# A change to a kernel

A Trainium2 kernel in raw Bass. Each change is traced through the code before it is run; then its result is given, and at the end why.

## The inputs

From the reference program:

~~~python
D_MODEL = 1024
BATCH = 1
SEQ = 1024
DEPTH = 2
DEC_BATCH = 1
DEC_SEQ = 64
PAST_LEN = 2048
CHUNK = 64
N_EVEN = (DEPTH + 1) // 2
N_ODD = DEPTH // 2
PLE_DIM = 256
D_A = D_MODEL // 2
CONV_W = 3
H_F = 8
HD_F = 64
D_F = H_F * HD_F
D_MIX = D_A + D_F
IN_COLS = 3 * D_A + 3 * D_F + H_F
IN_SPLITS = (D_A, 2 * D_A, 3 * D_A, 3 * D_A + D_F, 3 * D_A + 2 * D_F, 3 * D_A + 3 * D_F)
QBLK = 128
HD_R = 64
H_R = D_MODEL // HD_R
LORA_W = 64
LORA_A = 64
LORA_G = 128
D_FF = -(-8 * D_MODEL // (3 * 256)) * 256
NORM_EPS = 1e-6
GN_EPS = 64e-5
L2_EPS = 1e-12
NEG_INF = -1e30
RWKV_NAMES = ('r_mu', 'r_w_r', 'r_w_k', 'r_w_v', 'r_w_o', 'r_w0', 'r_w1', 'r_w2', 'r_a0', 'r_a1', 'r_a2',
              'r_g1', 'r_g2', 'r_k_k', 'r_k_a', 'r_r_k', 'r_ln_w', 'r_ln_b')
kernel_name = 'hybrid_conv_fox_rwkv7_stream_step'
~~~

The reference program's inputs, by name, type and shape:

~~~text
x_prompt: float32 [1, 1024, 1024]
x_sample: float32 [1, 64, 1024]
p_prompt: float32 [2, 1, 1024, 256]
p_sample: float32 [2, 1, 64, 256]
cache_k: float32 [1, 1, 2048, 8, 64]
cache_v: float32 [1, 1, 2048, 8, 64]
cache_logf: float32 [1, 1, 2048, 8]
state_conv: float32 [1, 1, 2, 512]
state_shift: float32 [1, 1, 1024]
state_wkv: float32 [1, 1, 16, 64, 64]
mix_norm_pre: float32 [2, 1024]
mix_norm_post: float32 [2, 1024]
ffn_norm_pre: float32 [2, 1024]
ffn_norm_post: float32 [2, 1024]
e_w_in: float32 [1, 1024, 3080]
e_b_f: float32 [1, 8]
e_conv_w: float32 [1, 3, 512]
e_w_out: float32 [1, 1024, 1024]
r_mu: float32 [1, 6, 1024]
r_w_r: float32 [1, 1024, 1024]
r_w_k: float32 [1, 1024, 1024]
r_w_v: float32 [1, 1024, 1024]
r_w_o: float32 [1, 1024, 1024]
r_w0: float32 [1, 1024]
r_w1: float32 [1, 1024, 64]
r_w2: float32 [1, 64, 1024]
r_a0: float32 [1, 1024]
r_a1: float32 [1, 1024, 64]
r_a2: float32 [1, 64, 1024]
r_g1: float32 [1, 1024, 128]
r_g2: float32 [1, 128, 1024]
r_k_k: float32 [1, 1024]
r_k_a: float32 [1, 1024]
r_r_k: float32 [1, 16, 64]
r_ln_w: float32 [1, 1024]
r_ln_b: float32 [1, 1024]
f_w_gate: float32 [2, 1024, 2816]
f_w_up: float32 [2, 1024, 2816]
f_w_down: float32 [2, 2816, 1024]
ple_norm: float32 [2, 1024]
ple_gate: float32 [2, 1024, 1024]
ple_proj: float32 [2, 256, 1024]
~~~

## The kernel

This version passes the check below. Parts that the changes do not touch are left out, as marked.

~~~python
from contextlib import ExitStack, contextmanager
import numpy as np
import concourse.bass as bass
from concourse import mybir
F32 = mybir.dt.float32
F32R = mybir.dt.float32r
BF16 = mybir.dt.bfloat16
U8 = mybir.dt.uint8
ALU = mybir.AluOpType
ACT = mybir.ActivationFunctionType
AX_X = mybir.AxisListType.X
P = 128
# ... lines 13 to 18 left out
T = S0 + DEC
# ... lines 20 to 30 left out
HR = 16
NPAIR = HR // 2
# ... lines 33 to 46 left out
FIRST_HALF = [sum(qb < 4 for qb, _, _ in ROWS), sum(f == 0 for f, _, _ in COLS)]
# ... lines 48 to 53 left out
assert sum(DOWN) == HALF
# ... lines 55 to 68 left out
        self.engine, self.n, self.per, self.i = engine, {}, {}, None
    def val(self, name, off=0):
        base = self.n.get(name, 0) + off
        if self.per.get(name):
            return self.i * self.per[name] + base
        return base
# ... lines 75 to 81 left out
        before = dict(self.n)
# ... lines 83 to 103 left out
def build_trunk(nc, I, O, stop=99):
    ctx = ExitStack()
    with ctx:
# ... lines 107 to 117 left out
        A = sb("A", [P, KT, T])
        B = sb("B", [P, NF, T])
        W = sb("W", [P, SLOTS, WCOLS])
        TM = sb("TM", [P, 4, T])
# ... lines 122 to 181 left out
        key2 = [A[:, 0, :], A[:, 1, :]]
# ... lines 183 to 186 left out
        def part(cols):
            nonlocal o_
            o_ += NPAIR * cols
            return Bf[:, o_ - NPAIR * cols:o_].rearrange("p (a n) -> p a n", a=NPAIR)
# ... lines 191 to 194 left out
        for _ in range(2):
            BK.append(part(P))
            UV.append(part(P))
            BKUV.append(Bf[:, o_ - 2 * NPAIR * P:o_].rearrange("p (j a n) -> p a j n", j=2, a=NPAIR))
        P1 = part(C)
        assert o_ <= NF * T
        ST, MT, Y = (Tf[:, NPAIR * C * j:NPAIR * C * (j + 1)].rearrange("p (a n) -> p a n", a=NPAIR)
# ... lines 202 to 205 left out
        eLC = sb("eLC", [P, NPAIR, NCHUNK + 1])
        def pieces(p, j=0):
            return sum(PIECES[:p]) + j
        def groups(p, j=0):
            return sum(GROUPS[:p]) + j
        def halves(p, f=0):
            return sum(HALVES[:p]) + f
# ... lines 213 to 222 left out
        def c3(ap):
            return ap.rearrange("p (c n) -> p c n", c=NCH)
        def pset(s):
            return ps[:, NCH * s:NCH * s + NCH, 0:CH]
        d_cum = scratch("d_cum", [HF, SEQ])
        d_cums = scratch("d_cums", [HF, NALL])
        d_x = {n: scratch(f"d_{n}", [NPAIR, P, T]) for n in
               ("w", "a", "g", "r", "k", "sum")}
        d_h = scratch("d_h", [P, KT, T])
        d_y = scratch("d_y", [P, KT, T])
        d_bk = scratch("d_bk", [NPAIR, P, (NCHUNK + 1) * P])
        d_ar = scratch("d_ar", [NPAIR, P, (NCHUNK + 1) * P])
        d_v = scratch("d_v", [NPAIR, P, (NCHUNK + 1) * C])
        names = ["setup", "held", "x_in", "mm_done", "read0", "read1", "w_used", "wl_ready", "xh_ready", "xl_ready", "h_out", "h_in", "sq_ready", "sq_used", "rs_ready", "h_sums",
# ... lines 237 to 240 left out
                 "b_out", "key_scaled", "sum_out", "pair_done", "rn_used", "k_used", "k_scale", "vh_ready", "key_rn", "l_in0", "l_in1", "gn_in0", "gn_in1", "mean_in", "gn_used", "shift_in", "conv_out",
                 "zi0", "zi1", "z_dup", "g_done", "g_ready", "m_init", "tok_done", "tok_read", "n_done", "n_ready", "mt_ready", "a_done", "a_ready", "u_done", "u_ready", "st_done", "oo_done", "oo_read", "st_read", "m_ready", "y_done", "y_ready",
                 "z_done", "m_first", "c_in", "st_ready", "state_in", "state_out",                  "y_out0", "y_out1", "y_in", "mid_ready", "mid_hi", "mid_split", "dve_p", "act_p", "gn_ready"]
        S = {n: sem(n) for n in names}
# ... lines 245 to 321 left out
        def _(pe):
# ... lines 323 to 325 left out
            def unit(chunks, xs, cols=P, rows=P, ws=None):
                s, mm, rd = t.unit()
                pe.wait_ge(S[f"read{s}"], t.val(f"read{s}", -1))
                n, total = 0, sum(chunks)
# ... lines 330 to 344 left out
            def split_unit(xh, xl, cols=P, arriving=False, chunks=(KT,), mids=False):
                s, mm, rd = t.unit()
                pe.wait_ge(S[f"read{s}"], t.val(f"read{s}", -1))
                k0, total = 0, sum(chunks)
# ... lines 349 to 691 left out
            for pair in range(NPAIR):
                pe.wait_ge(S["key_sq"], pair + 1)
                sums(k("pair"), TM[:, 1, :])
                if pair + 1 < NPAIR:
# ... lines 696 to 874 left out
            for i in range(NPAIR):
                if i + 1 < NPAIR:
# ... lines 877 to 879 left out
            pe.wait_ge(S["gn_ready"], NPAIR)
# ... lines 881 to 883 left out
        def _(act):
# ... lines 885 to 891 left out
            def root(scale=1.0 / D, e=0):
                s, mm, rd = t.unit()
                act.wait_ge(S["mm_done"], mm)
                nc.scalar.activation(c3(TM[:, 3, :]), pset(s), ACT.Ln, scale=scale,
# ... lines 896 to 898 left out
            def copy_unit(dst, cols=P, func=ACT.Copy, **kw):
                s, mm, rd = t.unit()
                act.wait_ge(S["mm_done"], mm)
                nc.scalar.activation(c3(dst)[0:cols], pset(s)[0:cols], func, **kw).then_inc(S[f"read{s}"], 1)
                return s, rd
            def upper(src, dst):
                for j in range(KT):
                    act.wait_ge(S["normed"], t.up("normed"))
                    nc.scalar.activation(dst[j], src[j], ACT.Copy).then_inc(S["xh_ready"], 1)
            def upper_of_block():
                for j in range(KT):
                    nc.scalar.activation(Br[:, j, :], B[:, 8 + j, :], ACT.Copy).then_inc(S["xh_ready"], 1)
# ... lines 911 to 920 left out
            for tt in range(9):
# ... lines 922 to 924 left out
                nc.scalar.activation(Vt[0:n, tt, :], ps[0:n, NCH * s, :], ACT.Copy).then_inc(S[f"read{s}"], 1)
# ... lines 926 to 928 left out
            def turned_sums():
                act.wait_ge(S["ckt_done"], 1)
                whole = 8 + NBLK - 1
                nc.scalar.activation(CKT[:, 0:whole].rearrange("p k h -> p (k h)"), ps[:, 6, 0:HF * whole], ACT.Copy)
                nc.scalar.activation(CKT[0:C, whole], ps[0:C, 6, HF * whole:HF * whole + HF],
                                     ACT.Copy).then_inc(S["ckt_ready"], 1)
# ... lines 935 to 942 left out
            for c in range(NA):
# ... lines 944 to 949 left out
                nc.scalar.activation(c3(TM[:, 0, :]), pset(s), ACT.Copy).then_inc(S[f"read{s}"], 1)
                t.up("ax_ready")
                t.skip(2)
            def spread(p, f):
                act.wait_ge(S["mb_done"], halves(p, f) + 1)
                if p < NA:
                    if p:
                        act.wait_ge(S["x_ready"], 2 * groups(p - 1, len(COLS) if f else FIRST_HALF[1]))
                    nc.scalar.activation(MB[f], ps[:, 0:2, :], ACT.Copy).then_inc(S["mb_read"], 1)
                else:
                    act.wait_ge(S["x_ready"], 2 * (groups(p - 1) if p > NA else groups(p - 1, FIRST_HALF[1])))
                    nc.scalar.activation(MBS[p % 2], ps[:, 0, 0:P], ACT.Copy).then_inc(S["mb_read"], 1)
# ... lines 962 to 999 left out
            def output_tiles(count):
                log_and_exp()
                for j in range(count):
                    s, mm, rd = t.unit()
                    act.wait_ge(S["mm_done"], mm)
                    nc.scalar.activation(c3(A[:, j, :]), pset(s), ACT.Copy).then_inc(S[f"read{s}"], 1)
# ... lines 1006 to 1013 left out
            def channel_mixer(l):
# ... lines 1015 to 1019 left out
                def mid_tiles(i, j, at, first=False):
# ... lines 1021 to 1024 left out
                    nc.scalar.activation(c3(TM[:, j, :]), pset(s), ACT.Silu).then_inc(S[f"read{s}"], 1)
# ... lines 1026 to 1028 left out
                    nc.scalar.activation(hi, TM[:, j, :], ACT.Copy).then_inc(S["mid_hi"], 1)
                    t.up("mid_hi")
                for half in range(2):
# ... lines 1032 to 1038 left out
                    if half == 0:
                        for j in range(KT):
# ... lines 1041 to 1046 left out
                            nc.scalar.activation(c3(TM[:, j % 2, :]), pset(s), ACT.Copy).then_inc(S[f"read{s}"], 1)
# ... lines 1048 to 1057 left out
                with t.loop(KT // 2, mm_done=4, read0=2, read1=2, h_ready=2) as i:
                    for j in range(2):
# ... lines 1060 to 1062 left out
                        nc.scalar.activation(c3(TM[:, j, :]), pset(s), ACT.Sigmoid).then_inc(S[f"read{s}"], 1)
# ... lines 1064 to 1073 left out
            def mix(n, k0=0, k1=KT):
                for kt in range(k0, k1):
                    j = t.n.get("xn_tmp", 0) % 2
                    if t.some("xn_tmp", -1):
                        act.wait_ge(S["xn_ready"], t.val("xn_tmp", -1))
                    nc.scalar.activation(TM[:, j, :], A[:, kt, :], ACT.Copy,
                                         scale=mub[:, n, kt:kt + 1]).then_inc(S["xn_tmp"], 1)
                    t.up("xn_tmp")
            def stage_first(func, bias):
                for n in range(KT):
                    j = n % 4
                    s, mm, rd = t.unit()
                    act.wait_ge(S["mm_done"], mm)
                    if n >= 4:
                        t.up(f"xs{j}", 16)
                        act.wait_ge(S[f"xs{j}"], t.val(f"xs{j}"))
                    nc.scalar.activation(c3(B[:, 18 + j, :]), pset(s), func,
                                         bias=v1(bias, n)).then_inc(S[f"read{s}"], 1)
            def stage(func=ACT.Copy, bias=None):
                with t.loop(2, mm_done=4, read0=2, read1=2, xs0=16, xs1=16, xs2=16, xs3=16) as i:
                    for j in range(4):
                        s, mm, rd = t.unit()
                        act.wait_ge(S["mm_done"], mm)
                        act.wait_ge(S[f"xs{j}"], t.val(f"xs{j}"))
                        t.up(f"xs{j}", 16)
                        kw = dict(bias=vec[:, V[bias], bass.ds(i * 4 + j, 1)]) if bias else {}
                        nc.scalar.activation(c3(B[:, 18 + j, :]), pset(s), func, **kw).then_inc(S[f"read{s}"], 1)
            def staged(n, bufs):
                j = n % bufs
                s, mm, rd = t.unit()
                act.wait_ge(S["mm_done"], mm)
                act.wait_ge(S[f"xs{j}"], t.val(f"xs{j}"))
                t.up(f"xs{j}", 16)
                nc.scalar.activation(c3(B[:, 18 + j, :]), pset(s), ACT.Copy).then_inc(S[f"read{s}"], 1)
            def upper_mixed(b, kt):
                act.wait_ge(S["xn_ready"], t.val("xn_tmp", kt + 1 - KT))
                nc.scalar.activation(Hr[:, kt, :], B[:, 8 * b + kt, :], ACT.Copy).then_inc(S["xh_ready"], 1)
            def hidden(slot, rows, func):
                s, mm, rd = t.unit()
                act.wait_ge(S["mm_done"], mm)
                nc.scalar.activation(c3(B[:, slot, :])[0:rows], pset(s)[0:rows], func).then_inc(S[f"read{s}"], 1)
            def twin_hidden(q, func):
                if q:
                    act.wait_ge(S["hid_ready"], q)
                s, mm, rd = t.unit()
                act.wait_ge(S["mm_done"], mm)
                nc.scalar.activation(c3(B[:, 16, :]), pset(s), func).then_inc(S[f"read{s}"], 1)
                act.wait_ge(S[f"read{s}"], rd)
                nc.scalar.activation(TWIN[q], B[:, 16, :], ACT.Copy).then_inc(S["hid_hi"], 1)
            mix(1)
            mix(4)
            twin_hidden(0, ACT.Tanh)
            mix(5)
            twin_hidden(1, ACT.Copy)
            mix(0)
            act.wait_ge(S["hid_ready"], 2)
            hidden(16, P, ACT.Sigmoid)
            stage_first(ACT.Sigmoid, "w0")
            for j in range(4):
                t.up(f"xs{j}", 16)
            stage(ACT.Sigmoid, bias="a0")
            act.wait_ge(S["hs_out"], 16)
            for n in range(KT):
                staged(n, 4)
                upper_mixed(1, n)
            mix(2)
            for n in range(KT):
                staged(n, 2)
            for n in range(KT):
                upper_mixed(0, n)
            for n in range(KT):
                if n < 2:
                    mix(3, 4 * n, 4 * n + 4)
                staged(n, 2)
            for n in range(KT):
                upper_mixed(1, n)
            log_and_exp()
            act.wait_ge(S["xn_ready"], t.val("xn_tmp"))
            t.n["chunk"] = t.n["w0"] = t.n["w1"] = t.n["w2"] = t.n["w3"] = 0
            t.skip_chunks(CHUNKS[1] - 2 * KT)
            enter(t, "value")
            tmpK = DWf[:, 0:T]
# ... lines 1156 to 1162 stand in the diff
                nc.scalar.activation(TM[:, 1, :], key, ACT.Square).then_inc(S["key_sq"], 1)
                if pair:
                    act.wait_ge(S["k_used"], pair)
                nc.scalar.activation(tmpK, L["a"], ACT.Identity, scale=v1("ka", pair),
                                     bias=kab[:, pair:pair + 1]).then_inc(S["k_scale"], 1)
            def upper_value():
                slot, landed = t.chunk()
                act.wait_ge(S[f"w{slot}"], landed)
                nc.scalar.activation(wh_of(t), W[:, slot, 0:KT * P], ACT.Copy).then_inc(S["vh_ready"], 1)
            act.wait_ge(S["xs2"], 96)
            act.wait_ge(S["xs3"], 96)
            def value_tile(i):
                s, mm, rd = t.unit()
                act.wait_ge(S["mm_done"], mm)
                act.wait_ge(S[f"xs{i % 2}"], t.val(f"xs{i % 2}"))
                t.up(f"xs{i % 2}", 32)
                nc.scalar.activation(c3(B[:, 18 + i % 2, :]), pset(s), ACT.Copy).then_inc(S[f"read{s}"], 1)
            upper_value()
            upper_value()
            key_square(0)
            value_tile(0)
            for pair in range(NPAIR):
                L = Lb[pair % 2]
                s, mm, rd = t.unit()
                act.wait_ge(S["mm_done"], mm)
                if pair:
                    act.wait_ge(S["rn_used"], pair)
                nc.scalar.activation(c3(TM[:, 3, :]), pset(s), ACT.Ln, bias=eps[:, 2:3]).then_inc(S[f"read{s}"], 1)
                act.wait_ge(S[f"read{s}"], rd)
                nc.scalar.activation(TM[:, 3, :], TM[:, 3, :], ACT.Exp, scale=-0.5).then_inc(S["key_rn"], 1)
                act.wait_ge(S["dve_p"], t.up("dve_p"))
                if pair:
                    act.wait_ge(S["pair_done"], pair)
                nc.scalar.activation(expL, cumL, ACT.Exp, scale=-DECAY).then_inc(S["act_p"], 1)
                nc.scalar.activation(expnL, cumL, ACT.Exp, scale=DECAY).then_inc(S["act_p"], 1)
                act.wait_ge(S["act_p"], t.up("act_p"))
                t.up("act_p")
                for c0, n, o in ((P0, NCHUNK, 0), (S0, 1, NCHUNK)):
                    nc.scalar.activation(eLC[:, pair:pair + 1, o:o + n].rearrange("p a n -> p (a n)"),
                                         expL[:, c0 + C - 1:c0 + C * n:C], ACT.Copy)
                act.wait_ge(S["dve_p"], t.up("dve_p"))
                nc.scalar.activation(L["w"], L["w"], ACT.Exp, scale=-DECAY).then_inc(S["act_p"], 1)
                t.up("act_p")
                if pair + 2 < NPAIR:
                    upper_value()
                if pair + 1 < NPAIR:
                    key_square(pair + 1)
# ... lines 1210 to 1216 stand in the diff
                act.wait_ge(S["y_done"], t.up("y_done"))
                nc.scalar.activation(Y[:, 4 * g:4 * g + 4, :], half_of(g, 0), ACT.Copy).then_inc(S["y_ready"], 1)
            def turned_n(c, g):
                act.wait_ge(S["n_done"], t.up("n_done"))
                nc.scalar.activation(AB[c % 2][:, 4 * g:4 * g + 4, :], half_of(OUT_BANK, 256 * g), ACT.Copy).then_inc(S["n_ready"], 1)
            def token_major(c, g):
                act.wait_ge(S["tok_done"], t.up("tok_done"))
                for h in range(2):
                    nc.scalar.activation(BKUV[c % 2][:, 4 * g:4 * g + 4, :, C * h:C * h + C],
                                         ps[:, PREP_BANK + h, :].rearrange("p (a j n) -> p a j n", a=4, j=2),
                                         ACT.Copy).then_inc(S["tok_read"], 1)
            def from_state(g):
                act.wait_ge(S["a_done"], t.up("a_done"))
                nc.scalar.activation(P1[:, 4 * g:4 * g + 4, :], half_of(PU_BANK + g, 0), ACT.Copy).then_inc(S["a_ready"], 1)
            def solved(c, g):
                act.wait_ge(S["u_done"], t.up("u_done"))
                for h in range(2):
                    r = slice(C * h, C * h + C)
                    ins = nc.scalar.activation(UV[c % 2][r, 4 * g:4 * g + 4, r], half_of(PU_BANK + g, 0)[r], ACT.Copy)
                ins.then_inc(S["u_ready"], 1)
            def outputs(g, at):
                act.wait_ge(S["oo_done"], t.up("oo_done"))
                cols = slice(at, at + C) if isinstance(at, int) else bass.ds(at, C)
                nc.scalar.activation(A[:, 4 * g:4 * g + 4, cols], half_of(OUT_BANK, 256 * g), ACT.Copy).then_inc(S["oo_read"], 1)
            def chunk(c, at, prepare=True):
                n = c + 1
                take_y(0)
                turned_n(n, 1)
                from_state(0)
                take_y(1)
                from_state(1)
                take_y(0)
                solved(c, 0)
                take_y(1)
                solved(c, 1)
                token_major(n, 0)
                take_y(0)
                outputs(0, at)
                take_y(1)
                token_major(n, 1)
                take_y(0)
                outputs(1, at)
                take_y(1)
                take_y(0)
                take_y(1)
                if prepare:
                    turned_n(c + 2, 0)
            act.wait_ge(S["st_ready"], 1)
            act.sem_inc(S["oo_read"], 1)
            for g in range(2):
                turned_n(0, g)
            for g in range(2):
                token_major(0, g)
            for l in range(NL):
                for g in range(2):
                    take_y(g)
            turned_n(1, 0)
            for c in range(NCHUNK):
                chunk(c, P0 + C * c, prepare=c + 2 <= NCHUNK)
            for g in range(2):
                from_state(g)
            for g in range(2):
                solved(NCHUNK, g)
            for g in range(2):
                outputs(g, S0)
            def mean(i):
                t.unit()
            mean(0)
            for i in range(NPAIR):
                if i + 1 < NPAIR:
                    mean(i + 1)
                if i == 0:
                    act.wait_ge(S["state_out"], 1)
                act.wait_ge(S["mean_in"], i + 1)
                if i:
                    act.wait_ge(S["mm_done"], mm)
                nc.scalar.activation(TM[:, 1, :], B[:, 6 + i % 2, :], ACT.Square).then_inc(S["dev_sq"], 1)
                s, mm, rd = t.unit()
                act.wait_ge(S["mm_done"], mm)
                if i:
                    act.wait_ge(S["gn_used"], i)
                nc.scalar.activation(c3(TM[:, 2, :]), pset(s), ACT.Ln, scale=1.0 / C,
# ... lines 1299 to 1301 left out
            act.wait_ge(S["gn_ready"], NPAIR)
# ... lines 1303 to 1305 left out
        def _(dve):
# ... lines 1307 to 1402 left out
            nc.vector.tensor_scalar(c3(B[0:HF, 15, :]), pset(s)[0:HF], bf[:, 0:1], None,
# ... lines 1404 to 1430 left out
            for c in range(NA):
# ... lines 1432 to 1440 left out
                nc.vector.tensor_tensor(c3(TM[:, 1, :]), pset(s), c3(TM[:, 0, :]), ALU.mult).then_inc(S[f"read{s}"], 1)
# ... lines 1442 to 1457 left out
                nc.vector.tensor_tensor(c3(B[:, 8 + c, :]), pset(s), c3(TM[:, 2, :]), ALU.mult).then_inc(S[f"read{s}"], 1)
# ... lines 1459 to 1525 left out
            def channel_mixer(l):
# ... lines 1527 to 1532 left out
                def mid_tile(i, j, at, last=False):
# ... lines 1534 to 1543 left out
                    nc.vector.tensor_tensor(c3(TM[:, j, :]), pset(s), c3(TM[:, j, :]), ALU.mult).then_inc(S[f"read{s}"], 1)
# ... lines 1545 to 1550 left out
                for half in range(2):
# ... lines 1552 to 1560 left out
                    for m in range(KT):
# ... lines 1562 to 1568 left out
                        if half:
# ... lines 1570 to 1572 left out
                            nc.vector.tensor_tensor(c3(A[:, m, :]), pset(s), c3(A[:, m, :]), ALU.add).then_inc(S[f"read{s}"], 1)
# ... lines 1574 to 1580 left out
                def ple_tiles(i, last):
                    for j in range(2):
# ... lines 1583 to 1589 left out
                        nc.vector.tensor_tensor(c3(TM[:, j, :]), pset(s), c3(TM[:, j, :]), ALU.mult).then_inc(S[f"read{s}"], 1)
# ... lines 1591 to 1634 left out
            def lower_mixed(b):
                for kt in range(KT):
                    dve.wait_ge(S["xh_ready"], t.up("xh_ready"))
                    nc.vector.tensor_tensor(Br[:, 8 * b + kt, :], B[:, 8 * b + kt, :], Hr[:, kt, :],
                                            ALU.subtract).then_inc(S["xl_ready"], 1)
                    t.up("xl_ready")
            def split_weights(done):
                slot, landed = t.chunk()
                if done:
                    dve.wait_ge(S["mm_done"], done)
                dve.wait_ge(S[f"w{slot}"], landed)
                w, wh = W[:, slot, 0:KT * P], wh_of(t)
                step(nc.vector.tensor_copy(wh, w))
                nc.vector.tensor_tensor(Wr[:, slot, 0:KT * P], w, wh, ALU.subtract).then_inc(S["wl_ready"], 1)
                t.up("wl_ready")
            t.n["chunk"] = t.n["w0"] = t.n["w1"] = t.n["w2"] = t.n["w3"] = 0
            def lower_hidden(q):
                dve.wait_ge(S["hid_hi"], q + 1)
                nc.vector.tensor_tensor(TWIN[q][LOW], B[LOW, 16, :], TWIN[q][LOW], ALU.subtract).then_inc(S["hid_ready"], 1)
            t.skip_chunks(CHUNKS[1] - 4 * KT - 3)
            enter(t, "lora")
            mix(0, 1)
            mix(1, 4)
            dve.wait_ge(S["twin_in2"], 16)
            split_weights(0)
            lower_hidden(0)
            mix(2, 5)
            dve.wait_ge(S["twin_in3"], 16)
            split_weights(0)
            lower_hidden(1)
            mix(3, 0)
            t.skip_chunks(1)
            enter(t, "rkv")
            split_weights(mm0 + 11)
            lower_mixed(1)
            split_weights(mm0 + 19)
            mix(4, 2)
            for m in range(2, KT + 1):
                split_weights(mm0 + 27 + m - 1)
            lower_mixed(0)
            split_weights(mm0 + 27 + KT)
            dve.wait_ge(S["mm_done"], read_by[3])
            step(nc.vector.memset(B[:, 8:16, 0:1], 0.0))
            mix(5, 3, 0, 4)
            split_weights(mm0 + 27 + KT + 1)
            mix(5, 3, 4, 8)
            for m in range(KT + 3, 2 * KT):
                split_weights(mm0 + 27 + m - 1)
            enter(t, "value")
            dve.wait_ge(S["xs2"], 96)
            dve.wait_ge(S["xs3"], 96)
            lower_mixed(1)
            t.skip(43)
            dve.wait_ge(S["mm_done"], read_by[4])
            step(nc.vector.memset(reset, 1.0))
            nc.vector.memset(reset[:, P0:P0 + SEQ:C], 0.0)
            step(nc.vector.memset(reset[:, S0:S0 + 1], 0.0))
            def chunks(ap, n=P, o=0):
                v = ap.rearrange("p (c n) -> p c n", n=n)
                return v[:, 0:NCHUNK, o:o + C], v[:, NCHUNK, o:o + C]
            def tokens(ap):
                return ap[:, P0:P0 + SEQ].rearrange("p (c n) -> p c n", n=C), ap[:, S0:T]
            def lower_value(pair):
                slot, landed = t.chunk()
                dve.wait_ge(S["vh_ready"], pair + 1)
                nc.vector.tensor_tensor(Wr[:, slot, 0:KT * P], W[:, slot, 0:KT * P], wh_of(t),
                                        ALU.subtract).then_inc(S["wl_ready"], 1)
                t.up("wl_ready")
            tmpK = DWf[:, 0:T]
            lower_value(0)
            lower_value(1)
            for pair in range(NPAIR):
                key, L = key2[pair % 2], Lb[pair % 2]
                dve.wait_ge(S[f"l_in{pair % 2}"], t.up(f"l_in{pair % 2}", 64))
                nc.vector.tensor_tensor_scan(cumL, reset, L["w"], 0.0, ALU.mult, ALU.add).then_inc(S["dve_p"], 1)
                dve.wait_ge(S["dve_p"], t.up("dve_p"))
                nc.vector.tensor_tensor(L["w"], cumL, L["w"], ALU.subtract).then_inc(S["dve_p"], 1)
                t.up("dve_p")
                dve.wait_ge(S["k_scale"], pair + 1)
                dve.wait_ge(S["key_scaled"], pair + 1)
# ... lines 1715 to 1721 stand in the diff
                stt(key, TM[:, 3, :], 1.0 / L2_EPS, key, ALU.min, ALU.mult).then_inc(S["rn_used"], 1)
                dve.wait_ge(S["rn_used"], t.up("rn_used"))
                step(nc.vector.tensor_tensor(tmpA, key, L["a"], ALU.mult))
                if pair:
                    dve.wait_ge(S["b_out"], 32 * pair)
                dve.wait_ge(S["act_p"], t.up("act_p", 2))
                for dst, x, y in zip(chunks(ar_out, o=C), tokens(L["r"]), tokens(expL)):
                    nc.vector.tensor_tensor(dst, x, y, ALU.mult)
                for dst, x, y in zip(chunks(bk_out), tokens(tmpA), tokens(expnL)):
                    nc.vector.tensor_tensor(dst, x, y, ALU.mult)
                for dst, x, y in zip(chunks(bk_out, o=C), tokens(L["k"]), tokens(expnL)):
                    nc.vector.tensor_tensor(dst, x, y, ALU.mult)
                dve.wait_ge(S["act_p"], t.up("act_p"))
                if pair + 2 < NPAIR:
                    lower_value(pair + 2)
                for dst, x, y in zip(chunks(ar_out), tokens(key), tokens(L["w"])):
                    ins = stt(dst, x, -1.0, y, ALU.mult, ALU.mult)
                ins.then_inc(S["pair_done"], 1)
# ... lines 1740 to 1745 stand in the diff
            for c in (0, S0 - PAD):
                nc.vector.memset(A[:, :, c:c + PAD], 0.0)
            def four(ap, n=C):
                return ap.rearrange("p (a n) -> p a n", a=1).to_broadcast([ap.shape[0], 4, n])
            nc.vector.memset(ST, 0.0).then_inc(S["st_ready"], 1)
            dve.wait_ge(S["st_ready"], 1)
            for j in range(2):
                dve.sem_inc(S["c_in"], 1)
            def half_of(bank, o):
                return ps[:, bank, o:o + 256].rearrange("p (a n) -> p a n", a=4)
            def turn_m(c, g):
                nc.vector.transpose(MT[:, 4 * g:4 * g + 4, :].rearrange("p a n -> p (a n)"),
                                    Ms[c % 2][:, 4 * g:4 * g + 4, :].rearrange("p a n -> p (a n)")).then_inc(S["mt_ready"], 1)
            def turn_first(c, g):
                dve.wait_ge(S["m_first"], t.up("m_first"))
                dve.sem_inc(S["held"], 1)
                turn_m(c, g)
            def take_z(c, l, g):
                dve.wait_ge(S["z_done"], t.up("z_done"))
                dve.sem_inc(S["held"], 1)
                nc.vector.copy_predicated(Ms[c % 2][:, 4 * g:4 * g + 4, :], four(lvl[:, l + 1, :]),
                                          half_of(g, 256)).then_inc(S["m_ready"], 1)
                t.up("m_ready")
                if l + 1 < NL:
                    dve.wait_ge(S["m_ready"], t.val("m_ready"))
                    dve.sem_inc(S["held"], 1)
                    turn_m(c, g)
            def gram_bank(h):
                return ps[:, PREP_BANK + h, :].rearrange("p (a n) -> p a n", a=4)
            def first_m(c, g):
                if g == 0:
                    dve.wait_ge(S["m_init"], t.up("m_init"))
                    dve.sem_inc(S["held"], 1)
                dve.wait_ge(S["g_done"], t.up("g_done"))
                dve.sem_inc(S["held"], 1)
                for h in range(2):
                    r = slice(C * h, C * h + C)
                    ins = nc.vector.copy_predicated(Ms[c % 2][r, 4 * g:4 * g + 4, :], four(lvl[r, 0, :]),
                                                    gram_bank(h)[r, :, C - C * h:P - C * h])
                ins.then_inc(S["m_first"], 1)
            def masked(c, g, h):
                ins = nc.vector.tensor_tensor(Gs[c % 2].rearrange("p a (h n) -> p a h n", h=2)[:, 4 * g:4 * g + 4, h, :],
                                              gram_bank(h), four(k("gram_odd" if h else "gram_even"), P), ALU.mult)
                if h:
                    ins.then_inc(S["g_ready"], 1)
            def new_state(at, g):
                st = ST[:, 4 * g:4 * g + 4, :]
                dve.wait_ge(S["st_done"], t.up("st_done"))
                nc.vector.tensor_tensor(st, half_of(PU_BANK + g, 0), st, ALU.add).then_inc(S["st_read"], 1)
                dve.wait_ge(S["st_read"], t.up("st_read"))
                nc.vector.tensor_tensor(st, st, eLC[:, 4 * g:4 * g + 4, at].to_broadcast([P, 4, C]),
                                        ALU.mult).then_inc(S["c_in"], 1)
            def chunk(c, at, prepare=True):
                n, m = c + 1, c + 2
                turn_first(n, 0)
                turn_first(n, 1)
                for l in range(2):
                    take_z(n, l, 0)
                    take_z(n, l, 1)
                take_z(n, 2, 0)
                new_state(at, 0)
                take_z(n, 2, 1)
                take_z(n, 3, 0)
                if prepare:
                    first_m(m, 0)
                take_z(n, 3, 1)
                if prepare:
                    masked(m, 0, 0)
                new_state(at, 1)
                if prepare:
                    masked(m, 0, 1)
                take_z(n, 4, 0)
                if prepare:
                    first_m(m, 1)
                    masked(m, 1, 0)
                    masked(m, 1, 1)
                take_z(n, 4, 1)
            for g in range(2):
                first_m(0, g)
                masked(0, g, 0)
# ... lines 1826 to 1843 left out
            def mean(i):
# ... lines 1845 to 1848 left out
                stt(c3(B[:, 6 + i % 2, :]), pset(s), -1.0 / C, c3(A[:, i, :]), ALU.mult, ALU.add).then_inc(S[f"read{s}"], 1)
# ... lines 1850 to 1852 left out
            for i in range(NPAIR):
                if i + 1 < NPAIR:
# ... lines 1855 to 1868 left out
        def _(pool):
# ... lines 1870 to 1930 left out
            def lend_h(l):
                for j in range(KT):
                    pool.wait_ge(S["h_ready"], 24 * l + j + 1)
                    pool.dma_start(d_h[:, j, :], H[:, j, :]).then_inc(S["h_out"], 16)
                t.skip(KT + 2 + NF)
                for j in range(KT):
                    s, mm, rd = t.unit()
                    pool.wait_ge(S[f"read{s}"], rd)
                    pool.dma_start(d_y[:, j, :], TM[:, j % 2, :]).then_inc(S[f"y_out{j % 2}"], 16)
                    t.up(f"y_out{j % 2}", 16)
                t.skip(NF)
                pool.wait_ge(S["mm_done"], t.val("mm_done"))
                for j in range(2):
                    pool.wait_ge(S[f"y_out{j}"], t.val(f"y_out{j}"))
                for j in range(KT):
                    pool.dma_start(A[:, j, :], d_y[:, j, :]).then_inc(S["y_in"], 16)
                pool.wait_ge(S["h_out"], 16 * KT * (l + 1))
                pool.dma_start(H[:, :, :], d_h).then_inc(S["h_in"], 16)
                t.skip(KT + 2 + 2 * KT)
            def finish_y():
                pool.wait_ge(S["h_ready"], 48)
                pool.sem_inc(S["held"], 1)
                store(O["y"], H[:, :, :])
                pool.wait_ge(S["out_done"], t.val("out_done"))
            lend_h(0)
            if stop < 2:
                pool.wait_ge(S["h_ready"], 24)
                pool.sem_inc(S["held"], 1)
                store(O["y"], H[:, :, :])
                pool.wait_ge(S["out_done"], t.val("out_done"))
                return
            pool.wait_ge(S["h_ready"], 24)
            pool.dma_start(d_h, H[:, :, :]).then_inc(S["hs_out"], 16)
            pool.wait_ge(S["shift_in"], 1)
            store(O["shift"], last[:, :, :])
            UPTO = 1 + 9 + 8 + 1 + 3 * NA + KT + 2 + 2 * NF + 2 * KT + 2 + 2 * KT + 1
            t.n["mm_done"], t.n["read0"], t.n["read1"] = UPTO, (UPTO + 1) // 2, UPTO // 2
            def keep(name):
                with t.loop(2, mm_done=4, read0=2, read1=2, xs0=16, xs1=16, xs2=16, xs3=16) as i:
                    for j in range(4):
                        s, mm, rd = t.unit()
                        pool.wait_ge(S[f"read{s}"], rd)
                        pool.sem_inc(S["held"], 1)
                        pool.dma_start(d_x[name][bass.ds(i * 4 + j, 1)].rearrange("a p n -> (a p) n"),
                                       B[:, 18 + j, :]).then_inc(S[f"xs{j}"], 16)
                        t.up(f"xs{j}", 16)
            t.skip(3)
            for name in "wag":
                keep(name)
            for name in "rk":
                with t.loop(4, mm_done=2, read0=1, read1=1, xs0=16, xs1=16) as i:
                    for j in range(2):
                        s, mm, rd = t.unit()
                        pool.wait_ge(S[f"read{s}"], rd)
                        pool.sem_inc(S["held"], 1)
                        pool.dma_start(d_x[name][bass.ds(i * 2 + j, 1)].rearrange("a p n -> (a p) n"),
                                       B[:, 18 + j, :]).then_inc(S[f"xs{j}"], 16)
                        t.up(f"xs{j}", 16)
            for j in range(4):
                pool.wait_ge(S[f"xs{j}"], t.val(f"xs{j}"))
            pool.wait_ge(S["mm_done"], t.val("mm_done"))
            def load_pair(i):
                for n in "rkwa":
                    pool.dma_start(Lb[i % 2][n], d_x[n][i]).then_inc(S[f"l_in{i % 2}"], 16)
            load_pair(0)
            load_pair(1)
            def value_tile(i):
                s, mm, rd = t.unit()
                pool.wait_ge(S[f"read{s}"], rd)
                j = i % 2
                pool.dma_start(d_v[i, :, 0:SEQ], B[:, 18 + j, P0:P0 + SEQ]).then_inc(S[f"xs{j}"], 16)
                pool.dma_start(d_v[i, :, SEQ:SEQ + C], B[:, 18 + j, S0:T]).then_inc(S[f"xs{j}"], 16)
                t.up(f"xs{j}", 32)
            value_tile(0)
            for i in range(NPAIR):
                pool.wait_ge(S["pair_done"], i + 1)
                pool.dma_start(d_bk[i], bk_out).then_inc(S["b_out"], 16)
                pool.dma_start(d_ar[i], ar_out).then_inc(S["b_out"], 16)
                t.skip(1)
                if i + 1 < NPAIR:
# ... lines 2011 to 2017 stand in the diff
            pool.wait_ge(S["b_out"], 32 * NPAIR)
            for j in range(4):
                pool.wait_ge(S[f"xs{j}"], t.val(f"xs{j}"))
            pool.wait_ge(S["st_ready"], 1)
            def load_chunk(c, at):
                for src, dst, n in ((d_bk, ZB[c % 2][:, :, 0:P], P), (d_ar, ZA[c % 4][:, :, C:C + P], P),
                                    (d_v, ZV[c % 2][:, :, C:P], C)):
                    cols = slice(at * n, at * n + n) if isinstance(at, int) else bass.ds(at * n, n)
                    pool.dma_start(dst, src.rearrange("a p n -> p a n")[:, :, cols]).then_inc(S[f"zi{c % 2}"], 16)
            def double_chunk(c):
                pool.wait_ge(S[f"zi{c % 2}"], t.up(f"zi{c % 2}", 48))
                pool.sem_inc(S["held"], 1)
                nc.gpsimd.tensor_copy(ZB[c % 2][:, :, P:P + C], ZB[c % 2][:, :, 0:C])
                nc.gpsimd.tensor_copy(ZA[c % 4][:, :, 0:C], ZA[c % 4][:, :, P:P + C]).then_inc(S["z_dup"], 1)
            def init_m(c):
                nc.gpsimd.tensor_copy(Ms[c % 2], k("ident2").rearrange("p (a n) -> p a n", a=1)
                                      .to_broadcast([P, NPAIR, C])).then_inc(S["m_init"], 1)
            def chunk(c, at, prepare=True, load=True):
                pool.wait_ge(S["u_done"], t.up("u_done", 2))
                pool.sem_inc(S["held"], 1)
                if prepare:
                    init_m(c + 2)
                pool.wait_ge(S["tok_done"], t.up("tok_done", 2))
                pool.sem_inc(S["held"], 1)
                if load:
                    load_chunk(c + 3, at + 3)
                    double_chunk(c + 3)
            load_chunk(0, 0)
            load_chunk(1, 1)
            init_m(0)
            init_m(1)
            double_chunk(0)
            double_chunk(1)
            pool.wait_ge(S["tok_done"], t.up("tok_done", 2))
            load_chunk(2, 2)
            double_chunk(2)
            pool.wait_ge(S["hs_out"], 16)
            pool.dma_start(H[:, :, :], d_h).then_inc(S["hs_in"], 16)
            for c in range(NCHUNK):
                chunk(c, c, prepare=c + 2 <= NCHUNK, load=c + 3 <= NCHUNK)
            pool.wait_ge(S["c_in"], 2 + 2 * NCHUNK)
            store(O["wkv"][:, 0], ST)
            pool.wait_ge(S["out_done"], t.val("out_done"))
            pool.dma_start(ST, I["wkv"]).then_inc(S["state_in"], 16)
            pool.wait_ge(S["c_in"], 4 + 2 * NCHUNK)
            store(O["wkv"][:, 1], ST)
            for i in range(NPAIR):
                if i == 2:
                    pool.wait_ge(S["out_done"], t.val("out_done"))
                    pool.sem_inc(S["state_out"], 1)
                if i >= 2:
                    pool.wait_ge(S["gn_ready"], i - 1)
                sm_, vv, gate = (B[:, 3 * (i % 2) + j, :] for j in range(3))
                done = S[f"gn_in{i % 2}"]
                pool.dma_start(sm_, d_x["sum"][i]).then_inc(done, 16)
                pool.dma_start(vv[:, P0:P0 + SEQ], d_v[i, :, 0:SEQ]).then_inc(done, 16)
                pool.dma_start(vv[:, S0:T], d_v[i, :, SEQ:SEQ + C]).then_inc(done, 16)
                pool.dma_start(gate, d_x["g"][i]).then_inc(done, 16)
            t.skip(2 * NPAIR)
            lend_h(1)
            finish_y()
def shape_constants():
    i = np.arange(P)
    eye = np.eye(P, dtype=np.float32)
    pair = (i[:, None] // C == i[None, :] // C).astype(np.float32)
    causal = np.where(i[None, :] > i[:, None], np.float32(NEG), np.float32(0))
    c = np.arange(C)
    causal2 = np.where(c[None, :] > (i % C)[:, None], np.float32(NEG), np.float32(0))
    strict = (c[:, None] < c[None, :]).astype(np.float32)
    incl = (c[:, None] <= c[None, :]).astype(np.float32)
    gram_even = np.block([[incl, strict], [incl, strict]])
    gram_odd = np.block([[strict, incl], [strict, incl]])
    def level(n):
        same = (i[:, None] % C) // (2 * n) == i[None, :] // (2 * n)
        return (same & (i[:, None] % (2 * n) < n) & (i[None, :] % (2 * n) >= n))[:, :C]
    cst = np.concatenate([eye, np.ones((P, P), np.float32), pair, causal, causal2, gram_even, gram_odd,
                          np.vstack([eye[:C, :C]] * 2)], 1)
    lvl = np.stack([level(n) for n in LEVELS], 1).astype(np.float32).reshape(P, -1)
    return np.ascontiguousarray(cst), np.ascontiguousarray(lvl)
def kernel(**inputs):
# ... lines 2098 to 2128 left out
    arrays = {
# ... lines 2130 to 2151 left out
        "wkv": X["state_wkv"][0, 0].reshape(NPAIR, 2, C, C).transpose(1, 3, 0, 2).reshape(P, NPAIR, C),
    }
    shapes = {"y": (P, KT, T), "k": (P, NA, T), "v_p": (P, 8, 512), "v_s": (DEC, 512), "logf": (HF, T),
              "conv": (P, NA, 4), "shift": (P, 2, KT), "wkv": (P, 2, NPAIR, C)}
# ... lines 2156 to 2173 left out
    wkv = got["wkv"].reshape(2, C, 2, NPAIR, C).transpose(2, 3, 0, 4, 1).reshape(2, HR, C, C)
# ... lines 2175 to 2185 left out
~~~

## The check

Each version is built for the chip and then run in the instruction-level simulator with its race detector on. The run must end, and the outputs must be finite and agree with the reference within bounds. A version can fail by a data race, a semaphore race, a deadlock, NaN or inf, wrong values, a read of memory that it has not written, or a refusal by the build. The simulator fills memory that was never written with NaN and refuses most reads of bytes that still belong to an earlier tile.

## Change 1, to the kernel above

~~~diff
--- before.py
+++ after.py
@@ -1156,7 +1156,7 @@
             def key_square(pair):
                 key, L = key2[pair % 2], Lb[pair % 2]
                 if pair >= 2:
-                    act.wait_ge(S["pair_done"], pair - 1)
+                    act.wait_ge(S["sum_out"], 16 * (pair - 1))
                 act.wait_ge(S[f"l_in{pair % 2}"], t.up(f"l_in{pair % 2}", 64))
                 nc.scalar.activation(key, L["k"], ACT.Copy, scale=v1("kk", pair)).then_inc(S["key_scaled"], 1)
                 act.wait_ge(S["key_scaled"], pair + 1)
@@ -1210,7 +1210,8 @@
                     value_tile(pair + 1)
                 s, mm, rd = t.unit()
                 act.wait_ge(S["mm_done"], mm)
-                nc.scalar.activation(c3(TM[:, 2, :]), pset(s), ACT.Copy).then_inc(S[f"read{s}"], 1)
+                act.wait_ge(S["pair_done"], pair + 1)
+                nc.scalar.activation(c3(key2[pair % 2]), pset(s), ACT.Copy).then_inc(S[f"read{s}"], 1)
             def half_of(bank, o):
                 return ps[:, bank, o:o + 256].rearrange("p (a n) -> p a n", a=4)
             def take_y(g):
@@ -1715,7 +1716,7 @@
                 nc.vector.tensor_tensor(L["k"], tmpK, L["k"], ALU.mult).then_inc(S["k_used"], 1)
                 dve.wait_ge(S["k_used"], pair + 1)
                 if pair:
-                    dve.wait_ge(S["sum_out"], 16 * pair)
+                    dve.wait_ge(S["mm_done"], t.val("mm_done") + 3 * pair + 1)
                 stt(TM[:, 2, :], L["r"], v1("rk", pair), L["k"], ALU.mult, ALU.mult).then_inc(S["rk_ready"], 1)
                 t.up("rk_ready")
                 dve.wait_ge(S["key_rn"], t.up("key_rn"))
@@ -1740,6 +1741,7 @@
                 dve.wait_ge(S["pair_done"], t.up("pair_done"))
             t.skip(3 * NPAIR)
             dve.wait_ge(S["b_out"], 32 * NPAIR)
+            dve.wait_ge(S["sum_out"], 16 * NPAIR)
             dve.wait_ge(S["mm_done"], t.val("mm_done"))
             for u in range(2):
                 nc.vector.memset(ZV[u], 0.0)
@@ -2011,7 +2013,7 @@
                     value_tile(i + 1)
                 s, mm, rd = t.unit()
                 pool.wait_ge(S[f"read{s}"], rd)
-                pool.dma_start(d_x["sum"][i], TM[:, 2, :]).then_inc(S["sum_out"], 16)
+                pool.dma_start(d_x["sum"][i], key2[i % 2]).then_inc(S["sum_out"], 16)
                 if i + 2 < NPAIR:
                     load_pair(i + 2)
             pool.wait_ge(S["sum_out"], 16 * NPAIR)
~~~

### Trace

1. The hunks in order.
 - `key_square`, ACT: the guard before `key2[pair % 2]` is rewritten moves from `pair_done >= pair - 1` to `sum_out >= 16 * (pair - 1)`.
 - ACT loop: the rk sum is copied from `pset(s)` into `key2[pair % 2]` rather than `TM[:, 2, :]`, with a new wait `pair_done >= pair + 1`.
 - DVE: the guard on writing `TM[:, 2, :]` moves from `sum_out` to `mm_done >= t.val("mm_done") + 3 * pair + 1`.
 - DVE after the loop: a new wait `sum_out >= 16 * NPAIR`.
 - Pool: the store to `d_x["sum"][i]` reads `key2[i % 2]`.

2. `key_square` guard. key_square(2) waits for 16, key_square(5) for 64, key_square(7) for 96. It overwrites the buffer that held sum q-2, so stores 0..q-2 must have landed: q-1 stores, 16(q-1). Could a later store supply part of the count? The Trainium skill, on DMA, warns that in-flight DMAs sharing a semaphore can satisfy a wait together. Sum q-1 is copied by ACT in iteration q-1, after key_square(q) in the same iteration, and Pool waits `read{s}` for that copy. Only q-1 stores can exist at the wait, so the full count means all of them landed.

3. The guard dropped there also ordered key_square(q) behind DVE's reads of key q-2. ACT still waits `pair_done >= q - 1` before the copy in iteration q-2, earlier on its own queue. That order remains.

4. The new copy. In iteration p ACT runs key_square(p+1) on the opposite parity, value_tile(p+1), then the copy into parity p. DVE uses key p in the rn multiply, `tmpA`, and the last `stt(dst, x, -1.0, y, ...)`, whose increment is `pair_done` p+1. The copy waits for exactly that value. PE sums `TM[:, 1, :]`, the square, and ACT passed the Ln `mm_done` for it. No printed reader of key p remains when it is overwritten. The operand is an SBUF row of width T, as `TM[:, 2, :]` was, so `c3` gives the same shape.

5. Does 3*pair+1 name the right matmul unit? ACT's order gives, from base: value0=1, key0=2, value1=3, rk0=4, key1=5, value2=6, rk1=7; rk p is 3p+4. Pair 1 waits base+4, rk0; pair 4 waits base+13, rk3; pair 7 waits base+22, rk6. The base must exclude value0: DVE's `t.skip(43)` matches 3 hidden units plus five sets of 8, as Pool counts them, and the later `t.skip(3 * NPAIR)` counts 24 = 8 values + 8 keys + 8 rk. The tail agrees: key7 is 23 and rk7 is 24. `t.val` does not move inside the Python loop. The Trainium skill on TensorE states that matmuls complete in program order, so this count covers the PE read of `TM[:, 2, :]`.

6. Can the new waits form a cycle? For iteration p, ACT holds the rk copy until DVE finishes pair p. DVE needs `key_rn`, the three `act_p` increments, `vh_ready` p+3 when one remains, and `key_scaled` p+1: all issued by ACT before the copy. It also needs rk p-1 on PE and `b_out` 32p from Pool. Rk p-1 needs the slot of key p-1, already released by its Ln. Value p+1 (unit 3p+3) needs the slot of unit 3p+1, rk p-1, copied in ACT's previous iteration.

7. ACT in iteration p also waits in key_square(p+1) for sum p-1. Pool stores it after pair_done p, value_tile(p) and the rk copy p-1, all from ACT iteration p-1 or before. For p=1: sum 0 needs value 1 and copy 0, both issued. At p=7 there is no key_square; Pool reads copy 7 and stores sum 7. The chain advances.

8. Pool side. The store waits `rd` for the same unit, and `i % 2` matches ACT's parity. Then load_pair(i+2) refills L; it still follows `pair_done` i+1 at the loop top, and no L row is read by the copy. `d_x["sum"]` keeps its F32 [P, T] layout.

9. After the loop. DVE memsets columns of all A rows, rows 0 and 1 included; the added `sum_out >= 128` covers stores 6 and 7. ACT's later `outputs` into A stand behind `st_ready`, incremented by DVE after that wait. Pool reaches 128 without needing DVE's `st_ready`, so no cycle arises there.

10. Weighing: the riskiest access is the copy over `key2[pair % 2]`, closed by `pair_done >= pair + 1` before it and by `sum_out` before its next rewrite. The PE sums body is left out, but the unit counts agree with two independent skips. No fault stands; the forecast is a pass.

Verdict before the run: it passes the check (chance of passing: 88 in 100).

### Result

The version passed the check.

## Why change 1 passed

A near version failed with a data race:

~~~text
RaceCondition: Single-core race (core 0)
WRITE(A) without proper synchronization with prior op READ(A) that updates sum_out to 128, but this WRITE only waited on sum_out >= 112. The prior op is SDMA packets on SWDGE queue 0 (qPoolDynamic) engines 0,1,2,3,4,5,6,7,8,9,10,11,12,13,14,15 (#171 on engine 0).
Prior Instruction I-26389 :  PL DMACopy wait:S[read0]>=94 out=[dt.float32@d_sum_set+978432:[[1092, 128], [1, 1092]]] in=[dt.float32@A_set+1092:[[8736, 128], [1, 1092]]] queue=qPoolDynamic mode=Copy oob_is_err=True cce_op=AluOpType.bypass single_packet=False ant_dge_precooked=False  update:S[sum_out]+=16
[cut]
~~~

From that version to this one:

~~~diff
--- before.py
+++ after.py
@@ -1742,4 +1742,5 @@
             t.skip(3 * NPAIR)
             dve.wait_ge(S["b_out"], 32 * NPAIR)
+            dve.wait_ge(S["sum_out"], 16 * NPAIR)
             dve.wait_ge(S["mm_done"], t.val("mm_done"))
             for u in range(2):
~~~

The rk sum now sits in `key2[pair % 2]`, which is `A[:, 0, :]` or `A[:, 1, :]`, until Pool's store has read it. Inside the loop `act.wait_ge(S["sum_out"], 16 * (pair - 1))` guards the next key: key_square(7) asks for 96, so it covers sums 0 to 5. Nothing in the loop waits for the last two stores.

After the loop DVE memsets columns of every row of A: `nc.vector.memset(A[:, :, c:c + PAD], 0.0)`. The added `dve.wait_ge(S["sum_out"], 16 * NPAIR)` asks for 128, all eight stores, before that.

The near version differs only by that line. Its message names a Pool DMA reading `A_set+1092`, row 1, and writing `d_sum_set+978432`, which is 7 × 128 × 1092: the store of sum 7. The cut text hides the writer; it is likely this memset. The 112 it was credited with likely comes through `b_out`, since pair 7's `b_out` stores follow sum 6 on Pool's queue; sum 7 comes after them.

The rule is the message's: an engine's write must be synchronized with a DMA's earlier read of the same bytes, here the store that takes `sum_out` to 128. In the kernel before the change the store read `TM[:, 2, :]`, so A's memset had no such reader.

On a chip. No chip run of this version is shown, and a pass in the simulator leaves that open.

The trace in hindsight. The forecast was right, and step 9 decided it: it names the memset over rows 0 and 1 of A and the wait for 128, the one line the near version lacks. Step 4 correctly closes the copy over the key by `pair_done` p+1, and step 2's values 16, 64 and 96 recount.

Step 5: "rk p is 3p+4" is false at p = 7, where it gives 25; there is no value 8, so rk7 is unit 24, as the step's own tail says. The waits use only rk0 to rk6, up to base+22, so nothing depends on it.

The pass settles the doubt about a cycle in steps 6 and 7. The PE `sums` body is left out, so step 4's PE reads and step 5's unit order rest on counts kept by other engines.

To carry over. When a DMA's source moves into a buffer that later code reuses, check that the first write after the loop waits for the last stores, since a guard inside the loop that trails by two trips leaves the last two uncovered.
